# A change to a kernel

A Trainium2 kernel in Tile. Each change is traced through the code before it is run; then its result is given, and at the end why.

## The inputs

From the reference program:

~~~python
D_MODEL = 1024
BATCH = 1
SEQ = 256
DEPTH = 2
N_HEADS = 16
HEAD_DIM = D_MODEL // N_HEADS
N_KV_GROUPS = 4
HEADS_PER_GROUP = N_HEADS // N_KV_GROUPS
N_BRANCH = 3
CMP_LEN = 32
CMP_STRIDE = 16
CMP_HIDDEN = 4 * HEAD_DIM
SLC_LEN = 64
SLC_TOP_N = 16
WINDOW = 512
Q_BLOCK = 64
D_FF = 2816
CONV_WIDTH = 3
RMS_EPS = 1e-6
NEG_INF = -1e30
FORCE_SCORE = 1e30
kernel_name = "yoco_shortconv_nsa_macaron_trunk"
_drawn_inputs = setup_inputs
def setup_inputs(seed: int = 0) -> dict:
    key = jax.random.key(seed)
    ks = jax.random.split(key, 20)
    f32 = jnp.float32
    D = D_MODEL
    n_a = DEPTH // 2
    n_b = DEPTH - n_a
    kv_cols = N_BRANCH * 2 * N_KV_GROUPS * HEAD_DIM
    def dense(k, shape, fan_in):
        return jax.random.normal(k, shape, f32) * fan_in ** -0.5
    def small(k, shape, s):
        return jax.random.normal(k, shape, f32) * s
    return {
        "x": jax.random.normal(ks[0], (BATCH, SEQ, D), f32),
        "c": jax.random.normal(ks[1], (BATCH, D), f32),
        "ada_w": dense(ks[2], (DEPTH, D, 9 * D), D),
        "ada_b": small(ks[3], (DEPTH, 9 * D), 0.01),
        "norm_g": 1.0 + small(ks[4], (DEPTH, 3, 2, D), 0.05),
        "ffn_w_in": dense(ks[5], (DEPTH, 2, D, 2 * D_FF), D),
        "ffn_w_out": dense(ks[6], (DEPTH, 2, D_FF, D), D_FF),
        "a_w_in": dense(ks[7], (n_a, D, 3 * D), D),
        "a_conv": dense(ks[8], (n_a, CONV_WIDTH, D), CONV_WIDTH),
        "a_w_out": dense(ks[9], (n_a, D, D), D),
        "kv_norm_g": 1.0 + small(ks[10], (D,), 0.05),
        "kv_ada_w": dense(ks[11], (D, 2 * D), D),
        "kv_ada_b": small(ks[12], (2 * D,), 0.01),
        "kv_w": dense(ks[13], (D, kv_cols), D),
        "cmp_pos": small(ks[14], (2, CMP_LEN, HEAD_DIM), 0.1),
        "cmp_w1": dense(ks[15], (2, CMP_LEN * HEAD_DIM, CMP_HIDDEN), CMP_LEN * HEAD_DIM),
        "cmp_w2": dense(ks[16], (2, CMP_HIDDEN, HEAD_DIM), CMP_HIDDEN),
        "b_w_in": dense(ks[17], (n_b, D, N_HEADS * HEAD_DIM + N_BRANCH * N_HEADS), D),
        "b_w_out": dense(ks[18], (n_b, N_HEADS * HEAD_DIM, D), N_HEADS * HEAD_DIM),
    }
def setup_inputs(seed=0):
    import zlib
    import numpy as np
    out = dict(_drawn_inputs(seed))
    spreads = {}
    factors = {'ada_b': 2.838, 'kv_norm_g': 3.079, 'kv_ada_b': 8.0, 'cmp_pos': 9.158}
    for name, (base, spread) in spreads.items():
        noise = np.random.default_rng([zlib.crc32(name.encode()), seed]).standard_normal(out[name].shape)
        drawn = base * np.exp(spread * noise) if base else spread * noise
        out[name] = jnp.asarray(drawn.astype(out[name].dtype))
    for name, factor in factors.items():
        out[name] = (out[name] * factor).astype(out[name].dtype)
    return out
~~~

## The kernel

This version passes the check below.

~~~python
from contextlib import ExitStack
import numpy as np
import concourse.bass as bass
import concourse.tile as tile
from concourse import mybir
from concourse._compat import with_exitstack
F32 = mybir.dt.float32
F32R = mybir.dt.float32r
AF = mybir.ActivationFunctionType
OP = mybir.AluOpType
AX = mybir.AxisListType
D = 1024
S = 256
KC = 8
FC = 22
NH = 16
EPS = 1e-6
ADA = [(1, 0, 2), (4, 3, 5), (7, 6, 8), (10, 9, None), (19, 18, 11), (13, 12, 14), (16, 15, 17)]
class Trunk:
    RAW = 3
    UNITS = 6
    GEM = 3
    RATE_IN = (1.8, 1.5, 1.5, 1.5)
    RATE_OUT = (0.81, 0.75, 0.57, 0.75)
    RATE_0 = 0.7
    RATE_HEAD = 0.85
    RATE_CONV = 0.6
    RATE_OP = 0.0
    RATE_Q = 1.5
    def __init__(self, ctx, tc, aps, last_stage=6):
        self.tc, self.nc, self.a, self.last_stage = tc, tc.nc, aps, last_stage
        self.const = ctx.enter_context(tc.tile_pool(name="const", bufs=1))
        self.wp = ctx.enter_context(tc.tile_pool(name="wp", bufs=1))
        self.tmp = ctx.enter_context(tc.tile_pool(name="tmp", bufs=2))
        self.ps = ctx.enter_context(tc.tile_pool(name="ps", bufs=1, space=bass.MemoryType.PSUM))
        self.gem = ExitStack()
        self.gp = self.gem.enter_context(tc.tile_pool(name="gp", bufs=1))
        self.big = ctx.enter_context(ExitStack())
        ctx.enter_context(tc.manual_schedule())
    def w_init(self):
        a = self.a
        b = []
        for l in range(2):
            for s in range(2):
                if s == 1 and l == 0:
                    for p in range(4):
                        b += [(a["cu"][2 * p], 2), (a["cu"][2 * p + 1], 2), (a["bb"][p], 2)]
                    b += [(a["ao"][i], 2) for i in range(4)]
                if s == 1 and l == 1:
                    b += [(a["kvw"][i], 2) for i in range(6)]
                    b += [(a["bq"][i], 2) for i in range(4)]
                    b += [(a["bg"], 1)]
                    b += [(a["bo"][i], 2) for i in range(4)]
                b += [(a["wi"][l, s, f], 2) for f in range(0 if l or s else 3, FC)]
                b += [(a["wo"][l, s, d], 2) for d in range(11)]
        self.blocks = b
        self.units = [(i, u) for i, (_, n) in enumerate(b) for u in range(n)]
        self.raw, self.spl = {}, {}
        self.n_dma = self.n_spl = self.n_use = 0
    def w_dma(self, upto):
        while self.n_dma < min(upto, len(self.blocks)):
            src, n = self.blocks[self.n_dma]
            t = self.wp.tile([128, 2048], F32, name="raw", bufs=self.RAW)
            self.nc.sync.dma_start(t[:, :1024 if n == 1 else 2048], src)
            self.raw[self.n_dma] = t
            self.n_dma += 1
    def w_split(self, upto):
        nc = self.nc
        while self.n_spl < min(upto, len(self.units)):
            i, u = self.units[self.n_spl]
            self.w_dma(i + 1)
            raw = self.raw[i]
            hi = self.wp.tile([128, 1024], F32R, name="whi", bufs=self.UNITS)
            lo = self.wp.tile([128, 1024], F32R, name="wlo", bufs=self.UNITS)
            r = raw[:, u * 1024:u * 1024 + 1024]
            nc.scalar.activation(hi, r, AF.Copy)
            nc.vector.tensor_sub(lo, r, hi.bitcast(F32))
            self.spl[self.n_spl] = (hi, lo)
            self.n_spl += 1
            if u == self.blocks[i][1] - 1:
                self.raw.pop(i)
                self.w_dma(i + 1 + self.RAW)
    def w_take(self):
        i = self.n_use
        self.w_split(i + 1)
        self.n_use += 1
        return self.spl.pop(i)
    def w_ahead(self, more=0):
        self.w_split(self.n_use + self.UNITS - 1 + more)
    def g_init(self):
        o = []
        for sub in range(7):
            sc, sh, gt = ADA[sub]
            o += [((sc, k), (sh, k)) for k in range(KC)]
            if gt is not None:
                o += [((gt, k), (gt, k + 1)) for k in range(0, KC, 2)]
        self.g_order = o
        self.g_raw = {}
        self.n_gd = self.n_g = 0
        self.credit = 0.0
        self.g_hold = False
        self.g_count = dict.fromkeys(range(20), 0)
        self.g_done = set()
    def g_dma(self, upto):
        while self.n_gd < min(upto, len(self.g_order)):
            t = self.gp.tile([128, 2, D], F32, name="graw", bufs=self.GEM)
            self.nc.sync.dma_start(t, self.a["ada"][self.n_gd])
            self.g_raw[self.n_gd] = t
            self.n_gd += 1
    def g_step(self, n=1):
        nc = self.nc
        for _ in range(n):
            if self.n_g >= 2 * len(self.g_order):
                return
            q, h = divmod(self.n_g, 2)
            self.g_dma(q + 1)
            m, k = self.g_order[q][h]
            w = self.g_raw[q][:, h, :]
            nc.vector.scalar_tensor_tensor(w, w, 1.0, self.sc, op0=OP.mult, op1=OP.mult,
                                           accum_out=self.mod[:, m, k:k + 1])
            self.n_g += 1
            if h == 1:
                self.g_raw.pop(q)
                if not self.g_hold:
                    self.g_dma(q + 1 + self.GEM)
            self.g_count[m] += 1
            if self.g_count[m] == KC and m > 1:
                self.g_fin(m, 0, KC)
    def g_fin(self, m, k0, k1):
        nc = self.nc
        v = self.mod[:, m, k0:k1]
        nc.vector.tensor_add(v, v, self.modb[:, m, k0:k1])
        if m >= 18:
            if m == 19:
                nc.vector.scalar_tensor_tensor(v, v, 1.0, self.kvg[:, k0:k1], op0=OP.add, op1=OP.mult)
        else:
            l, r = divmod(m, 9)
            s, p = divmod(r, 3)
            if p == 1:
                nc.vector.scalar_tensor_tensor(v, v, 1.0, self.ng[:, l, s, 0, k0:k1], op0=OP.add, op1=OP.mult)
            elif p == 2:
                nc.vector.scalar_tensor_tensor(v, v, 1.0 if s == 1 else 0.5, self.ng[:, l, s, 1, k0:k1],
                                               op0=OP.mult, op1=OP.mult)
        self.g_done.add(m)
    def g_need(self, m):
        while m not in self.g_done:
            self.g_step()
    def pump(self, rate, more=-1):
        self.w_ahead(more)
        self.gem_pump(rate)
    def gem_pump(self, rate):
        self.credit += rate
        while self.credit >= 1:
            self.g_step()
            self.credit -= 1
    def mm3(self, out, wh, wl, xh, xl, start, stop):
        mm = self.nc.tensor.matmul
        mm(out, wh, xh, start=start, stop=False, skip_group_check=True)
        mm(out, wh, xl, start=False, stop=False, skip_group_check=True)
        mm(out, wl, xh, start=False, stop=stop, skip_group_check=True)
    def proj(self, hh, hl, n=1, nc_=2, each=None, out=None):
        out = out or [self.ps.tile([128, 2, S], F32, name="gu", bufs=4) for _ in range(n)]
        per = 4 if nc_ == 2 else 8
        i0 = self.n_use
        self.w_split(i0 + n * KC // per)
        self.n_use += n * KC // per
        for k0 in range(0, KC, per):
            un = [self.spl.pop(i0 + b * (KC // per) + k0 // per) for b in range(n)]
            for k in range(k0, k0 + per):
                for b in range(n):
                    for c in range(nc_):
                        at = ((k - k0) * nc_ + c) * 128
                        sl = slice(at, at + 128)
                        self.mm3(out[b][:, c, :], un[b][0][:, sl], un[b][1][:, sl], hh[:, k, :], hl[:, k, :],
                                 k == 0 and c == 0, k == KC - 1)
            if each:
                each()
        return out
    def tiny(self, name):
        return self.tmp.tile([128, 2], F32, name=name)
    def inverse(self, s, name, late=False):
        nc = self.nc
        q, v, iv, y, p, r = (self.tiny(n + name) for n in ("q", "v", "iv", "y", "p", "r"))
        nc.vector.tensor_scalar(v, s, 1.0 / D, EPS, op0=OP.mult, op1=OP.add)
        if late:
            nc.scalar.activation(q, v, AF.Sqrt)
        else:
            nc.scalar.activation(q, s, AF.Sqrt, bias=self.eps, scale=1.0 / D)
        nc.vector.reciprocal(iv, v)
        nc.vector.reciprocal(y, q)
        nc.vector.scalar_tensor_tensor(p, q, 0.5, iv, op0=OP.mult, op1=OP.mult)
        nc.vector.scalar_tensor_tensor(r, y, 0.5, p, op0=OP.mult, op1=OP.add)
        return r, iv
    def spread(self, r, tag):
        o = self.ps.tile([128, S], F32, name=tag, bufs=4 if tag == "gu" else 2)
        for h in range(2):
            self.nc.tensor.transpose(o[:, h * 128:h * 128 + 128], r[:, h:h + 1].to_broadcast([128, 128]), self.ident)
        return o
    def colsum(self, o, v, start, stop):
        for h in range(2):
            self.nc.tensor.matmul(o[:, h:h + 1], v[:, h * 128:h * 128 + 128], self.ones[:, 0:1],
                                  start=start and h == 0, stop=stop and h == 1, skip_group_check=True)
    def sum_x(self):
        nc = self.nc
        acc = self.tmp.tile([128, S], F32, name="sx", bufs=1)
        for k in range(KC):
            if k == 0:
                nc.scalar.activation(acc, self.x[:, k, :], AF.Square)
            else:
                q = self.tmp.tile([128, S], F32, name="e", bufs=12)
                nc.scalar.activation(q, self.x[:, k, :], AF.Square)
                nc.vector.tensor_add(acc, acc, q)
        self.sx_acc = acc
    def sum_x_fin(self):
        o = self.ps.tile([128, 2], F32, name="st", bufs=2)
        self.colsum(o, self.sx_acc, True, True)
        self.nc.vector.tensor_copy(self.sx, o)
    def make_t(self, k, ma, R):
        t = self.tmp.tile([128, S], F32, name="e", bufs=12)
        self.nc.vector.scalar_tensor_tensor(t, self.x[:, k, :], self.mod[:, ma, k:k + 1], R, op0=OP.mult, op1=OP.mult)
        return t
    def make_hi(self, k, mb, t, hh):
        self.nc.scalar.activation(hh[:, k, :], t, AF.Identity, bias=self.mod[:, mb, k:k + 1])
    def make_lo(self, k, mb, t, hh, hl):
        self.nc.vector.scalar_tensor_tensor(hl[:, k, :], t, self.mod[:, mb, k:k + 1], hh[:, k, :].bitcast(F32),
                                            op0=OP.add, op1=OP.subtract)
    def post_init(self, mg):
        self.mg = mg
        self.acc = {}
    def post_chunk(self, d, y):
        nc = self.nc
        st = {}
        for n in ("yy", "zz", "xz"):
            if d == 0:
                self.acc[n] = st[n] = self.tmp.tile([128, S], F32, name="a_" + n, bufs=1)
            else:
                st[n] = self.tmp.tile([128, S], F32, name="e", bufs=12)
        z = self.z[:, d, :]
        nc.scalar.activation(st["yy"], y, AF.Square)
        nc.scalar.activation(z, y, AF.Copy, scale=self.mod[:, self.mg, d:d + 1])
        nc.scalar.activation(st["zz"], y, AF.Square, scale=self.mod[:, self.mg, d:d + 1])
        nc.vector.tensor_mul(st["xz"], z, self.x[:, d, :])
        if 0 < d < KC - 1:
            for n in ("yy", "zz", "xz"):
                nc.vector.tensor_add(self.acc[n], self.acc[n], st[n])
        self.lastst = st
    def post_mid(self):
        yy = self.ps.tile([128, 2], F32, name="st", bufs=2)
        o = self.ps.tile([128, 4], F32, name="st", bufs=2)
        self.cs = {"yy": yy, "zz": o[:, 0:2], "xz": o[:, 2:4]}
        self.colsum(yy, self.acc["yy"], True, False)
    def post_finish(self, nxt, keep=False):
        nc = self.nc
        mm = nc.tensor.matmul
        cs = self.cs
        if nxt:
            self.colsum(cs["zz"], self.acc["zz"], True, False)
            self.wave = [self.ps.tile([128, 2, S], F32, name="gu", bufs=4) for _ in range(nxt[4])]
        self.colsum(cs["yy"], self.lastst["yy"], False, True)
        x, z = self.x, self.z
        if nxt:
            self.colsum(cs["xz"], self.acc["xz"], False, False)
            self.colsum(cs["zz"], self.lastst["zz"], False, False)
            self.colsum(cs["xz"], self.lastst["xz"], False, True)
        r, iv = self.inverse(cs["yy"], "1", True)
        R = self.spread(r, "gu")
        rz = {}
        def do_rz(k):
            if k < KC:
                rz[k] = self.tmp.tile([128, S], F32, name="e", bufs=12)
                nc.vector.tensor_mul(rz[k], z[:, k, :], R)
        def do_x(k):
            if k < KC:
                nc.vector.tensor_add(x[:, k, :], x[:, k, :], rz.pop(k))
        if not nxt:
            do_rz(0)
            for k in range(KC):
                do_rz(k + 1)
                do_x(k)
                nc.sync.dma_start(self.a["out"][:, k, :], x[:, k, :])
            return
        ma, mb, hh, hl = nxt[:4]
        a1, w, a2, a3 = (self.tiny(n) for n in ("a1", "wx", "a2", "a3"))
        nc.vector.tensor_mul(a1, iv, cs["zz"])
        nc.vector.scalar_tensor_tensor(a2, r, 2.0, cs["xz"], op0=OP.mult, op1=OP.mult)
        nc.vector.tensor_add(w, a1, self.sx)
        nc.vector.tensor_add(a3, a2, w)
        r2, _ = self.inverse(a3, "2")
        R2 = self.spread(r2, "y")
        do_rz(0)
        do_x(0)
        for k in range(KC):
            t = self.make_t(k, ma, R2)
            if k:
                self.make_hi(k, mb, t, hh)
                do_x(k + 1)
                do_rz(k + 2)
                self.make_lo(k, mb, t, hh, hl)
            else:
                nc.vector.tensor_scalar(hh[:, 0, :], t, self.mod[:, mb, 0:1], None, op0=OP.add)
                do_rz(1)
                self.make_lo(k, mb, t, hh, hl)
                do_x(1)
                do_rz(2)
            if k == 3 and nxt[4] == 3:
                self.w_ahead(1)
        if keep:
            self.R2 = self.tmp.tile([128, S], F32, name="R2", bufs=1)
            nc.scalar.activation(self.R2, R2, AF.Copy)
    def silu_table(self):
        t = self.tmp.tile([128, 1], F32, name="tbl")
        self.nc.scalar.activation(t, self.eps, AF.Silu)
    def sqrt_table(self):
        t = self.tmp.tile([128, 1], F32, name="tbl")
        self.nc.scalar.activation(t, self.eps, AF.Sqrt)
    def ffn(self, ia, fresh_x, nxt, kv=False):
        nc = self.nc
        hh, hl = self.hh, self.hl
        n = (0, 6, 9, 15).index(ia)
        if ia in (0, 15):
            hp = self.swap("hp")
            self.Hh = hp.tile([128, FC, S], F32R, name="Hh")
            self.Hl = hp.tile([128, FC, S], F32R, name="Hl")
        H, L = self.Hh, self.Hl
        hf = {}
        def evac_a(f, b):
            sg = self.tmp.tile([128, S], F32, name="e", bufs=12)
            hf[f] = self.tmp.tile([128, S], F32, name="e", bufs=12)
            nc.scalar.activation(sg, b[:, 0, :], AF.Silu)
            nc.vector.tensor_mul(hf[f], b[:, 1, :], sg)
        def evac_b(f):
            t = hf.pop(f)
            nc.scalar.activation(H[:, f, :], t, AF.Copy)
            nc.vector.tensor_sub(L[:, f, :], t, H[:, f, :].bitcast(F32))
        wave = self.proj(hh, hl, 3, out=self.wave) if ia else self.wave
        self.w_split(self.n_use + 3)
        self.g_dma(self.n_g // 2 + self.GEM)
        self.silu_table()
        if fresh_x:
            self.sum_x()
        pend = list(enumerate(wave))
        for f in range(3, FC):
            b = self.proj(hh, hl)[0]
            for q in pend:
                evac_a(*q)
                if f == 3:
                    evac_b(q[0])
            rate = self.RATE_IN[n] if ia or f > 8 else self.RATE_0
            self.gem_pump(rate / 2)
            self.w_ahead(-1)
            self.gem_pump(rate / 2)
            if f > 3:
                evac_b(f - 1)
            if fresh_x and f == 4:
                self.sum_x_fin()
            pend = [(f, b)]
        self.g_need(ia + 2)
        self.post_init(ia + 2)
        prev = None
        i = 0
        for d in range(8):
            y = self.ps.tile([128, S], F32, name="y", bufs=2)
            for f in range(FC):
                if i % 8 == 0:
                    wh, wl = self.w_take()
                sl = slice(i % 8 * 128, i % 8 * 128 + 128)
                self.mm3(y, wh[:, sl], wl[:, sl], H[:, f, :], L[:, f, :], f == 0, f == FC - 1)
                i += 1
                if f == 2:
                    if d == 0:
                        evac_a(*pend[0])
                        evac_b(FC - 1)
                        self.sqrt_table()
                    if prev:
                        self.post_chunk(*prev)
                        prev = None
                if i % 8 == 0:
                    self.pump(self.RATE_OUT[n] if d < 7 else 0, 0)
                if d == 7 and f == 13:
                    self.post_mid()
                if kv and f in (8, 16) and d < 4:
                    self.g_need(18)
                    k = 2 * d + f // 16
                    t = self.make_t(k, 19, self.R2)
                    self.make_hi(k, 18, t, hh)
                    self.make_lo(k, 18, t, hh, hl)
            prev = (d, y)
            if d == 5 and nxt:
                self.g_need(nxt[0])
                self.g_need(nxt[1])
        if kv:
            self.att_init()
            nxt = nxt and (*nxt, self.mh, self.ml, 1)
        self.post_chunk(*prev)
        self.post_finish(nxt, ia == 6)
    def conv(self, ia, nxt):
        nc = self.nc
        hh, hl = self.hh, self.hl
        H, L = self.Hh, self.Hl
        V = {}
        def gate(dc, b):
            cs = self.tmp.tile([128, S], F32, name="e", bufs=12)
            v = self.tmp.tile([128, 2 + S], F32, name="v", bufs=1)
            nc.scalar.activation(cs, b[:, 0, :], AF.Copy)
            nc.vector.memset(v[:, :2], 0.0)
            nc.vector.tensor_mul(v[:, 2:], b[:, 1, :], cs)
            y1 = self.tmp.tile([128, S], F32, name=("a_yy", "a_zz", "a_xz")[dc % 3], bufs=1)
            nc.vector.tensor_scalar(y1, v[:, 2:], self.cw[:, 2, dc:dc + 1], None, op0=OP.mult)
            nc.vector.scalar_tensor_tensor(y1, v[:, 1:1 + S], self.cw[:, 1, dc:dc + 1], y1, op0=OP.mult, op1=OP.add)
            nc.vector.scalar_tensor_tensor(y1, v[:, :S], self.cw[:, 0, dc:dc + 1], y1, op0=OP.mult, op1=OP.add)
            V[dc] = y1
        def out(p, b):
            m = [self.tmp.tile([128, S], F32, name="e", bufs=12) for _ in range(2)]
            for c in range(2):
                nc.vector.tensor_mul(m[c], b[:, c, :], V.pop(2 * p + c))
            for c in range(2):
                nc.scalar.activation(H[:, 2 * p + c, :], m[c], AF.Copy)
            return lambda: [nc.vector.tensor_sub(L[:, 2 * p + c, :], m[c], H[:, 2 * p + c, :].bitcast(F32))
                            for c in range(2)]
        def evac(i, b):
            p, q = divmod(i, 3)
            return gate(2 * p + q, b) if q < 2 else out(p, b)
        wave = self.proj(hh, hl, 3, out=self.wave)
        self.w_split(self.n_use + 3)
        self.sum_x()
        pend = list(enumerate(wave))
        for i in range(3, 12):
            b = self.proj(hh, hl)[0]
            then = [evac(*q) for q in pend]
            if i < 11:
                self.gem_pump(self.RATE_CONV)
            self.w_ahead(-1)
            for f in then:
                if f:
                    f()
            if i == 5:
                self.sum_x_fin()
            pend = [(i, b)]
        out(3, b)()
        self.sqrt_table()
        self.g_need(ia + 2)
        self.out_proj(H, L, ia + 2, nxt)
    def out_proj(self, H, L, mg, nxt):
        self.post_init(mg)
        prev = None
        i = 0
        for d in range(KC):
            y = self.ps.tile([128, S], F32, name="y", bufs=2)
            wh, wl = self.w_take()
            if prev:
                self.post_chunk(*prev)
            for k in range(KC):
                sl = slice(k * 128, k * 128 + 128)
                self.mm3(y, wh[:, sl], wl[:, sl], H[:, k, :], L[:, k, :], k == 0, k == KC - 1)
            self.pump(self.RATE_OP if d < 7 else 0, 0)
            if d == 5:
                self.g_need(nxt[0])
                self.g_need(nxt[1])
            prev = (d, y)
        self.post_mid()
        self.post_chunk(*prev)
        self.post_finish(nxt)
    def swap(self, name):
        self.big.close()
        return self.big.enter_context(self.tc.tile_pool(name=name, bufs=1))
    def att_init(self):
        nc, a = self.nc, self.a
        ap = self.ap = self.swap("ap")
        self.mh = ap.tile([128, KC, S], F32R, name="mh")
        self.ml = ap.tile([128, KC, S], F32R, name="ml")
        self.cst = ap.tile([128, a["cst"].shape[1]], F32, name="cst")
        nc.sync.dma_start(self.cst, a["cst"])
        self.w2 = ap.tile([128, 2, 192], F32, name="w2")
        nc.sync.dma_start(self.w2, a["w2"])
        cs = self.cst
        self.dist = cs[:, 0:256]
        self.biasc = cs[:, 256:768]
        self.rmask = cs[:, 768:776]
        self.someok = cs[:, 776:778]
        self.zb = self.z.rearrange("p k t -> p (k t)")
        self.KT = ap.tile([128, 2, 2, S], F32, name="KT")
        self.VN = ap.tile([128, 2, 2, S], F32, name="VN")
    def kv_proj(self):
        nc = self.nc
        hh, hl = self.hh, self.hl
        self.T2 = T2 = self.ap.tile([128, 2, 4, S], F32, name="q")
        self.g_hold = True
        left = 2 * self.n_gd - self.n_g
        for e in range(2):
            b = self.proj(hh, hl, out=self.wave[:1] if e == 0 else None)[0]
            kc = self.z[:, 2 * e:2 * e + 2, :]
            nc.scalar.activation(kc, b, AF.Copy)
            v = T2[:, e].rearrange("p (a h) t -> p a h t", h=2)
            nc.sync.dma_start(v[0:64, :, 0, :], kc[0:64])
            nc.sync.dma_start(v[0:64, :, 1, :], kc[64:128])
            nc.sync.dma_start(v[64:128, :, 0, 0:S - 1], kc[0:64, :, 1:])
            nc.sync.dma_start(v[64:128, :, 1, 0:S - 1], kc[64:128, :, 1:])
            self.w_ahead(-1)
            self.g_step(left // 3)
        self.w1 = []
        for br in range(2):
            b = self.proj(hh, hl)[0]
            nc.scalar.activation(self.KT[:, br], b, AF.Copy)
            self.w_ahead(-1)
            if br == 0:
                self.g_step(left - left // 3 * 2)
                self.w1_dma(3)
                self.sum_x()
        self.bT = [self.blocks_of(0), self.blocks_of(1)]
        for br in range(2):
            un = [self.w_take(), self.w_take()]
            for t in range(2):
                o = self.ps.tile([128, S], F32, name="y", bufs=2)
                ts = slice(t * 128, t * 128 + 128)
                for k in range(KC):
                    wh, wl = un[k // 4]
                    ws = slice(k % 4 * 256, k % 4 * 256 + 256)
                    mm = nc.tensor.matmul
                    mm(o, hh[:, k, ts], wh[:, ws], start=k == 0, stop=False)
                    mm(o, hl[:, k, ts], wh[:, ws], start=False, stop=False)
                    mm(o, hh[:, k, ts], wl[:, ws], start=False, stop=k == KC - 1)
                nc.scalar.activation(self.VN[:, t, br, :], o, AF.Copy)
            self.w_ahead(-1)
            if br == 0:
                self.sum_x_fin()
    def w1_dma(self, n):
        for i in range(len(self.w1), n):
            t = self.gp.tile([128, 2048], F32, name="graw", bufs=self.GEM)
            self.nc.sync.dma_start(t, self.a["w1"][i])
            self.w1.append(t)
    def blocks_of(self, e):
        at = 1024 * (1 - e)
        bT = self.zb[:, at:at + 960].rearrange("p (j g n) -> p j g n", j=16, g=4)
        for g in range(4):
            src = self.T2[:, e, g, :]
            ov = bass.AP(tensor=src.tensor, offset=src.offset, ap=[list(src.ap[0]), [2, 16], [16, 15]])
            self.nc.vector.tensor_add(bT[:, :, g, :], ov, self.pos[:, e, :, None].to_broadcast([128, 16, 15]))
        return bT
    def compress_a(self):
        nc = self.nc
        self.hid = []
        for e in range(2):
            bT = self.bT[e]
            o = self.ps.tile([128, S], F32, name="y", bufs=2)
            for i in range(2):
                w = self.w1[2 * e + i]
                for j in range(8):
                    jj = i * 8 + j
                    nc.tensor.matmul(o[:60], bT[:, jj].rearrange("p g n -> p (g n)"), w[:, j * 256:j * 256 + 256],
                                     start=jj == 0, stop=jj == 15)
                self.w1_dma(4)
            hd = self.tmp.tile([128, S], F32, name="e", bufs=12)
            nc.scalar.activation(hd[:60], o[:60], AF.Gelu_apprx_tanh)
            self.hid.append(hd)
        self.g_hold = False
        self.g_dma(self.n_g // 2 + self.GEM)
    def compress_b(self, q):
        nc = self.nc
        mm = nc.tensor.matmul
        hT = []
        for e in range(2):
            o = self.ps.tile([128, 2, 60], F32, name="st", bufs=2)
            for i in range(2):
                nc.tensor.transpose(o[:, i, :], self.hid[e][:60, i * 128:i * 128 + 128], self.ident[:60, :60])
            t = self.tmp.tile([128, 2, 60], F32, name="e", bufs=12)
            nc.vector.tensor_copy(t, o)
            hT.append(t)
        q(1)
        kp = self.ps.tile([128, 60], F32, name="st", bufs=2)
        for i in range(2):
            mm(kp, self.w2[:, i, 0:128], hT[0][:, i, :], start=i == 0, stop=i == 1)
        self.KC = self.ap.tile([128, 2, 32], F32, name="KC")
        nc.vector.memset(self.KC, 0.0)
        for h in range(2):
            p = slice(64 * h, 64 * h + 64)
            nc.vector.tensor_copy(self.KC[p, :, 16 * h:16 * h + 15],
                                  kp[p].rearrange("p (a h n) -> p a h n", a=2, h=2)[:, :, h, :])
        self.BD = self.ap.tile([128, 8, 128], F32, name="BD")
        rp = []
        vp = self.ps.tile([128, 2, 64], F32, name="st", bufs=2)
        for a in range(2):
            rep = self.tmp.tile([128, 2, 4, 32], F32, name="e", bufs=12)
            nc.vector.memset(rep, 0.0)
            for i in range(2):
                for h in range(2):
                    src = hT[1][:, i, (2 * a + h) * 15:(2 * a + h) * 15 + 15]
                    nc.vector.tensor_copy(rep[:, i, :, 16 * h:16 * h + 15], src[:, None, :].to_broadcast([128, 4, 15]))
            rp.append(rep)
        q(2)
        for a in range(2):
            for i in range(2):
                mm(vp[:, a, :], rp[a][:, i].rearrange("p c n -> p (c n)"), self.w2[:, i, 128:192],
                   start=a == 0 and i == 0, stop=a == 1 and i == 1, skip_group_check=True)
        for a in range(2):
            nc.vector.tensor_mul(self.BD[:, 4 * a:4 * a + 4].rearrange("p c (h d) -> p (c h) d", h=2),
                                 vp[:, a, None, :].to_broadcast([128, 8, 64]),
                                 self.rmask[:, :, None].to_broadcast([128, 8, 64]))
    def cmp_scores(self):
        nc = self.nc
        o = self.ps.tile([128, 2, 8, 32], F32, name="gu", bufs=4)
        for t in range(2):
            for c in range(8):
                nc.tensor.matmul(o[:, t, c, :], self.Q[:, c, t * 128:t * 128 + 128], self.KC[:, c // 4, :],
                                 start=t == 0 and c == 0, stop=t == 1 and c == 7, skip_group_check=True)
        self.co = o
    def cmp_soft(self):
        nc = self.nc
        o = self.co
        sf = self.zb[:, 1536:2048]
        s = sf.rearrange("p (a b) -> p a b", a=32)
        nc.vector.tensor_sub(sf, self.biasc, o.rearrange("p t c n -> p (t c n)"))
        m = self.tmp.tile([128, 32], F32, name="cm")
        l = self.tmp.tile([128, 32], F32, name="cl")
        nc.vector.tensor_reduce(m, s, axis=AX.X, op=OP.max)
        nc.vector.tensor_sub(s, s, m[:, :, None].to_broadcast([128, 32, 16]))
        nc.scalar.activation(sf, sf, AF.Exp)
        nc.vector.tensor_reduce(l, s, axis=AX.X, op=OP.add)
        nc.vector.tensor_scalar(l, l, 1e-30, None, op0=OP.max)
        nc.vector.reciprocal(m, l)
        nc.vector.tensor_mul(l.rearrange("p (t c) -> p t c", t=2), m.rearrange("p (t c) -> p t c", t=2), self.G[:, :, 0, :])
        for t in range(2):
            nc.vector.tensor_scalar(l[:, 16 * t:16 * t + 16], l[:, 16 * t:16 * t + 16], self.someok[:, t:t + 1], None, op0=OP.mult)
        nc.vector.tensor_mul(s, s, l[:, :, None].to_broadcast([128, 32, 16]))
        self.cp = sf
    def cmp_trans(self):
        nc = self.nc
        sf = self.cp
        pt = self.ps.tile([128, 2, S], F32, name="st", bufs=2)
        for t in range(2):
            for a in range(2):
                nc.tensor.transpose(pt[:, a, t * 128:t * 128 + 128], sf[:, (t * 2 + a) * 128:(t * 2 + a) * 128 + 128],
                                    self.ident)
        self.PcT = self.ap.tile([128, 2, S], F32, name="PcT")
        nc.scalar.activation(self.PcT, pt, AF.Copy)
    def q_proj(self, i):
        nc = self.nc
        if i == 0:
            self.Q = self.ap.tile([128, KC, S], F32, name="q")
        b = self.proj(self.mh, self.ml)[0]
        nc.scalar.activation(self.Q[:, 2 * i:2 * i + 2, :], b, AF.Copy, scale=-0.125)
        self.w_ahead(-1)
        self.gem_pump(self.RATE_Q)
    def gates(self):
        nc = self.nc
        b = self.proj(self.mh, self.ml, 1, 1)[0]
        g = self.tmp.tile([128, S], F32, name="e", bufs=12)
        nc.scalar.activation(g[:48], b[:48, 0, :], AF.Copy)
        o = self.ps.tile([128, 2, 48], F32, name="st", bufs=2)
        for t in range(2):
            nc.tensor.transpose(o[:, t, :], g[:48, t * 128:t * 128 + 128], self.ident[:48, :48])
        self.G = self.ap.tile([128, 2, 3, 16], F32, name="G")
        gv = self.G.rearrange("p t b h -> p t (b h)")
        nc.scalar.activation(gv, o, AF.Exp, scale=-1.0)
        nc.vector.tensor_scalar(gv, gv, 1.0, None, op0=OP.add)
        nc.vector.reciprocal(gv, gv)
    def heads(self):
        nc = self.nc
        mm = nc.tensor.matmul
        zb = self.zb
        st = {}
        def scores(i):
            c, h = divmod(i, 2)
            p = slice(64 * h, 64 * h + 64)
            s1 = self.ps.tile([128, 2, S], F32, name="gu", bufs=4)
            s0 = self.ps.tile([128, 2, 128], F32, name="gu", bufs=4)
            for br in range(2):
                mm(s1[:, br, :], self.Q[p, c, 128:256], self.KT[p, br, c // 4, :], start=br == 0, stop=br == 1,
                   skip_group_check=True)
            for br in range(2):
                mm(s0[:, br, :], self.Q[p, c, 0:128], self.KT[p, br, c // 4, 0:128], start=br == 0, stop=br == 1,
                   skip_group_check=True)
            st[i] = (s0, s1)
        def p_of(i):
            if i % 3 < 2:
                p = zb[:, i % 3 * 768:i % 3 * 768 + 768]
                return p[:, 512:].rearrange("p (b k) -> p b k", b=2), p[:, :512].rearrange("p (b k) -> p b k", b=2)
            p0 = self.tmp.tile([128, 2, 128], F32, name="p0", bufs=1)
            return p0, zb[:, 1536:].rearrange("p (b k) -> p b k", b=2)
        def bias(i):
            c, h = divmod(i, 2)
            head = (2 * (c // 4) + h) * 4 + c % 4
            st["b", i] = self.tmp.tile([128, S], F32, name="e", bufs=12)
            nc.scalar.activation(st["b", i], self.dist, AF.Copy, scale=2.0 ** (-8.0 * (head + 1) / NH))
        def soft_a(i):
            s0, s1 = st.pop(i)
            bs = st.pop(("b", i))
            mn = self.tmp.tile([128, 2, 2], F32, name="mn", bufs=4)
            l = self.tmp.tile([128, 2, 2], F32, name="ml", bufs=4)
            p0, p1 = p_of(i)
            for t, (s, p, b) in enumerate(((s0, p0, bs[:, 128:]), (s1, p1, bs))):
                for br in range(2):
                    nc.vector.tensor_tensor_reduce(p[:, br, :], s[:, br, :], b, 1.0, 3e38, OP.add, OP.min, mn[:, t, br:br + 1])
                    nc.scalar.activation(p[:, br, :], p[:, br, :], AF.Exp, bias=mn[:, t, br:br + 1], scale=-1.0,
                                         accum_out=l[:, t, br:br + 1])
            st[i] = (p0, p1, l)
        def soft_b(i):
            p0, p1, l = st[i]
            w = self.tmp.tile([128, 2, 2], F32, name="mw", bufs=4)
            nc.vector.reciprocal(w, l)
            nc.vector.tensor_mul(w, w, self.G[:, :, 1:3, i])
            for t, p in enumerate((p0, p1)):
                for br in range(2):
                    nc.vector.tensor_scalar(p[:, br, :], p[:, br, :], w[:, t, br:br + 1], None, op0=OP.mult)
        def trans(i):
            p0, p1, _ = st.pop(i)
            T = self.ap.tile([128, 2, 384], F32, name="pt", bufs=2)
            for br in range(2):
                o = self.ps.tile([128, 384], F32, name="st", bufs=2)
                nc.tensor.transpose(o[:, 0:128], p0[:, br, :], self.ident)
                nc.tensor.transpose(o[:, 128:256], p1[:, br, 0:128], self.ident)
                nc.tensor.transpose(o[:, 256:384], p1[:, br, 128:256], self.ident)
                if br == 0:
                    nc.scalar.activation(T[:, br, :], o, AF.Copy)
            st[i] = T
            return lambda: nc.vector.tensor_copy(T[:, 1, :], o)
        def pv(i):
            c, h = divmod(i, 2)
            T = st.pop(i)
            if h == 0:
                st["o"] = self.ps.tile([128, S], F32, name="y", bufs=2)
                mm(st["o"], self.BD[:, c, :], self.PcT[:, c // 4, :], start=True, stop=False, skip_group_check=True)
            o = st["o"][64 * h:64 * h + 64]
            g = 2 * (c // 4) + h
            for br in range(2):
                mm(o, self.VN[:, 0, br, g * 64:g * 64 + 64], T[:, br, 0:256], start=False, stop=False, skip_group_check=True)
                mm(o[:, 128:256], self.VN[:, 1, br, g * 64:g * 64 + 64], T[:, br, 256:384], start=False, stop=br == 1,
                   skip_group_check=True)
            return (c, st["o"]) if h else None
        def evac(c, o):
            nc.scalar.activation(self.hh[:, c, :], o, AF.Copy)
            nc.vector.tensor_sub(self.hl[:, c, :], o, self.hh[:, c, :].bitcast(F32))
        for i in range(3):
            bias(i)
        self.cmp_scores()
        scores(0)
        self.cmp_soft()
        soft_a(0)
        scores(1)
        soft_a(1)
        soft_b(0)
        scores(2)
        self.cmp_trans()
        done = None
        for i in range(NH):
            late = trans(i)
            if i + 1 < NH:
                soft_b(i + 1)
            if i + 2 < NH:
                soft_a(i + 2)
            late()
            if i + 3 < NH:
                bias(i + 3)
            if done:
                evac(*done)
            done = pv(i - 1) if i else None
            if i + 3 < NH:
                scores(i + 3)
            self.gem_pump(self.RATE_HEAD)
        if done:
            evac(*done)
        evac(*pv(NH - 1))
    def nsa(self, nxt):
        self.kv_proj()
        self.compress_a()
        self.q_proj(0)
        self.compress_b(self.q_proj)
        self.q_proj(3)
        self.gates()
        self.heads()
        self.sqrt_table()
        self.g_need(14)
        self.out_proj(self.hh, self.hl, 14, nxt)
    def run(self):
        nc, a = self.nc, self.a
        c = self.const
        self.w_init()
        self.g_init()
        self.x = c.tile([128, KC, S], F32, name="x")
        self.z = c.tile([128, KC, S], F32, name="z")
        self.hh = c.tile([128, KC, S], F32R, name="hh")
        self.hl = c.tile([128, KC, S], F32R, name="hl")
        self.sc = self.gp.tile([128, D], F32, name="sc")
        self.sx = c.tile([128, 2], F32, name="sxt")
        self.mod = c.tile([128, 20, 8], F32, name="mod")
        self.ones = c.tile([128, 128], F32, name="ones")
        self.eps = c.tile([128, 1], F32, name="eps")
        sm = c.tile([128, a["sm"].shape[1]], F32, name="sm")
        self.ident = sm[:, 320:448]
        cc = a["c"]
        nc.sync.dma_start(self.sc, bass.AP(tensor=cc.tensor, offset=cc.offset, ap=[[0, 128], [1, D]]))
        nc.sync.dma_start(self.x, a["x"])
        nc.sync.dma_start(sm, a["sm"])
        first = []
        def first_dma():
            t = self.wp.tile([128, 2048], F32, name="raw", bufs=self.RAW)
            nc.sync.dma_start(t[:, :1536], a["wf"][len(first)])
            first.append(t)
        self.g_dma(1)
        first_dma()
        self.g_dma(3)
        first_dma()
        self.modb = sm[:, 0:160].rearrange("p (m k) -> p m k", m=20)
        self.ng = sm[:, 160:256].rearrange("p (l s e k) -> p l s e k", l=2, s=3, e=2)
        self.kvg = sm[:, 256:264]
        self.cw = sm[:, 264:288].rearrange("p (t k) -> p t k", t=3)
        self.pos = sm[:, 288:320].rearrange("p (e j) -> p e j", e=2)
        nc.vector.memset(self.ones, 1.0)
        nc.vector.memset(self.eps, EPS)
        nc.scalar.activation(self.sc, self.sc, AF.Silu)
        one = c.tile([128, KC], F32, name="one")
        nc.vector.tensor_scalar(one, self.modb[:, 1, :], 1.0, None, op0=OP.add)
        self.sqrt_table()
        acc = [self.tmp.tile([128, S], F32, name="e", bufs=12) for _ in range(2)]
        for k in range(KC):
            q = acc[k] if k < 2 else self.tmp.tile([128, S], F32, name="e", bufs=12)
            nc.scalar.activation(q, self.x[:, k, :], AF.Square)
            if k > 1:
                nc.vector.tensor_add(acc[k % 2], acc[k % 2], q)
        o = self.ps.tile([128, 2], F32, name="st", bufs=2)
        for i in range(2):
            self.colsum(o, acc[i], i == 0, i == 1)
        self.g_step(1)
        nc.vector.tensor_copy(self.sx, o)
        self.g_step(1)
        R = self.spread(self.inverse(self.sx, "2")[0], "y")
        self.wave = [self.ps.tile([128, 2, S], F32, name="gu", bufs=4) for _ in range(3)]
        hs = {}
        def lo(k):
            nc.vector.tensor_sub(self.hl[:, k, :], hs.pop(k), self.hh[:, k, :].bitcast(F32))
        for k in range(KC):
            self.g_hold = k > 4
            if k:
                self.g_step(2)
            if k in (1, 4):
                first_dma()
            v = self.mod[:, 1, k:k + 1]
            nc.vector.scalar_tensor_tensor(v, v, one[:, k:k + 1], self.ng[:, 0, 0, 0, k:k + 1], op0=OP.add, op1=OP.mult)
            t = self.make_t(k, 1, R)
            v = self.mod[:, 0, k:k + 1]
            nc.vector.tensor_add(v, v, self.modb[:, 0, k:k + 1])
            h = hs[k] = self.tmp.tile([128, S], F32, name="e", bufs=12)
            nc.scalar.activation(h, t, AF.Identity, bias=v)
            nc.scalar.activation(self.hh[:, k, :], h, AF.Copy)
            for b in range(3):
                for c in range(2):
                    at = (k % 2 * 3 + b) * 256 + c * 128
                    nc.tensor.matmul(self.wave[b][:, c, :], first[k // 2][:, at:at + 128], h,
                                     start=k == 0 and c == 0, stop=k == KC - 1, skip_group_check=True)
            if k:
                lo(k - 1)
            if k == 4:
                self.w_dma(1)
            if k == 6:
                self.w_dma(2)
                self.g_dma(self.n_g // 2 + 1)
        lo(KC - 1)
        self.w_dma(3)
        self.g_hold = False
        self.g_done |= {0, 1}
        h = (self.hh, self.hl)
        n = self.last_stage
        self.ffn(0, False, (4, 3, *h, 3) if n > 1 else None)
        if n == 1: return
        self.conv(3, (7, 6, *h, 3) if n > 2 else None)
        if n == 2: return
        self.ffn(6, True, (10, 9, *h, 3) if n > 3 else None)
        if n == 3: return
        self.ffn(9, True, (13, 12) if n > 4 else None, kv=True)
        if n == 4: return
        self.nsa((16, 15, *h, 3) if n > 5 else None)
        if n == 5: return
        self.ffn(15, True, None)
@with_exitstack
def trunk_kernel(ctx, tc, aps, last_stage=6):
    t = Trunk(ctx, tc, aps, last_stage)
    t.run()
    t.big.close()
    t.gem.close()
def lay(inp):
    f = {n: np.asarray(v) for n, v in inp.items()}
    r = {}
    ca = np.ascontiguousarray
    r["x"] = ca(f["x"][0].T.reshape(KC, 128, S).transpose(1, 0, 2))
    r["c"] = ca(f["c"])
    ada = np.concatenate([f["ada_w"].transpose(0, 2, 1).reshape(18, D, D), f["kv_ada_w"].T.reshape(2, D, D)])
    ada = ada.reshape(20, KC, 128, D)
    blocks = []
    for sc, sh, gt in ADA:
        blocks.append(np.stack([ada[sc], ada[sh]], 2))
        if gt is not None:
            blocks.append(ada[gt].reshape(4, 2, 128, D).transpose(0, 2, 1, 3))
    r["ada"] = ca(np.concatenate(blocks))
    modb = np.concatenate([f["ada_b"].reshape(18, 8, 128), f["kv_ada_b"].reshape(2, 8, 128)])
    cols = [modb.reshape(160, 128), f["norm_g"].reshape(96, 128), f["kv_norm_g"].reshape(8, 128),
            f["a_conv"].reshape(24, 128), f["cmp_pos"].reshape(32, 128)]
    r["sm"] = ca(np.concatenate([*cols, np.eye(128, dtype=np.float32)]).T)
    def cols128(w):
        v = w.reshape(KC, 128, 4, 2, 128)
        return ca(v.transpose(2, 1, 3, 0, 4)).reshape(4, 128, 2048)
    def cols256(w, pairs):
        v = w.reshape(KC, 128, -1).transpose(1, 0, 2)
        return ca(np.stack([np.concatenate([v[:, :, o:o + 128] for o in p], -1) for p in pairs])).reshape(len(pairs), 128, 2048)
    F = FC * 128
    r["wi"] = np.stack([np.stack([cols256(f["ffn_w_in"][l, s], [(i * 128, F + i * 128) for i in range(FC)])
                                  for s in range(2)]) for l in range(2)])
    v = r["wi"][0, 0, :3].reshape(3, 128, 4, 2, 256)
    r["wf"] = ca(v.transpose(2, 1, 3, 0, 4)).reshape(4, 128, 1536)
    wo = f["ffn_w_out"].reshape(2, 2, FC, 128, 8, 128).transpose(0, 1, 4, 2, 3, 5).reshape(2, 2, 11, 16, 128, 128)
    r["wo"] = ca(wo.transpose(0, 1, 2, 4, 3, 5)).reshape(2, 2, 11, 128, 2048)
    aw = f["a_w_in"][0]
    r["cu"] = cols256(aw, [(D + i * 128, 2 * D + i * 128) for i in range(8)])
    r["bb"] = cols256(aw, [(i * 256, i * 256 + 128) for i in range(4)])
    r["ao"] = cols128(f["a_w_out"][0])
    kv = f["kv_w"]
    r["kvw"] = cols256(kv, [(o * 256, o * 256 + 128) for o in (0, 1, 2, 4, 3, 5)])
    r["w1"] = ca(f["cmp_w1"].reshape(2, 2, 8, 128, 256).transpose(0, 1, 3, 2, 4)).reshape(4, 128, 2048)
    w2 = f["cmp_w2"].reshape(2, 2, 128, 64)
    r["w2"] = ca(np.concatenate([w2[0], w2[0], w2[1]], -1).transpose(1, 0, 2))
    heads = [(2 * (c // 4) + h) * 4 + c % 4 for c in range(8) for h in range(2)]
    order = np.concatenate([np.arange(64) + 64 * h for h in heads])
    bw = f["b_w_in"][0]
    r["bq"] = cols256(bw[:, order], [(i * 256, i * 256 + 128) for i in range(4)])
    gates = np.zeros((D, 128), np.float32)
    gates[:, :48] = bw[:, [D + b * NH + h for b in range(3) for h in heads]]
    r["bg"] = ca(gates.reshape(KC, 128, 128).transpose(1, 0, 2)).reshape(128, 1024)
    r["bo"] = cols128(f["b_w_out"][0][order])
    r["cst"] = consts(heads)
    return r
def consts(heads):
    big = 1e32
    q = np.arange(128)[:, None]
    j = np.arange(256)[None, :]
    dist = np.where(j - 128 <= q, q + 128 - j, big).astype(np.float64)
    slope = 2.0 ** (-8.0 * (np.array(heads) + 1) / NH)
    t = np.arange(2)[None, :, None] * 128 + q[:, :, None]
    n = np.arange(16)[None, None, :]
    dc = t - (16 * n + 31)
    ok = (dc >= 0) & (n < 15)
    bc = np.where(ok[:, :, None, :], -slope[None, None, :, None] * dc[:, :, None, :], -1e30)
    row = np.arange(128)[:, None]
    ch = np.arange(8)[None, :]
    rm = row // 16 == ch
    parts = [dist, bc.reshape(128, 512), rm, ok.any(-1)]
    return np.ascontiguousarray(np.concatenate([p.astype(np.float32) for p in parts], 1))
def kernel(**inputs):
    import concourse.bacc as bacc
    from concourse.bass_utils import run_bass_kernel_spmd
    arrays = {f"in_{n}_dram": v for n, v in lay(inputs).items()}
    nc = bacc.Bacc("TRN2", target_bir_lowering=False, num_devices=1)
    aps = {n[3:-5]: nc.dram_tensor(n, v.shape, mybir.dt.from_np(v.dtype), kind="ExternalInput").ap()
           for n, v in arrays.items()}
    aps["out"] = nc.dram_tensor("out_0_dram", (128, KC, S), F32, kind="ExternalOutput").ap()
    with tile.TileContext(nc) as tc:
        trunk_kernel(tc, aps)
    r = run_bass_kernel_spmd(nc, [arrays], core_ids=[0])
    got = r.results[0]["out_0_dram"]
    return np.ascontiguousarray(got.transpose(2, 1, 0)).reshape(1, S, D)
~~~

## The check

Each version is built for the chip and then run in the instruction-level simulator with its race detector on. The run must end, and the outputs must be finite and agree with the reference within bounds. A version can fail by a data race, a semaphore race, a deadlock, NaN or inf, wrong values, a read of memory that it has not written, or a refusal by the build. The simulator fills memory that was never written with NaN and refuses most reads of bytes that still belong to an earlier tile. Tile gives a tile its slot at its first write; tiles of one tag take their slots in the order in which the code first writes them, while other ready work may be reordered; a deadlock over slots is found when the kernel is built.

## Change 1, to the kernel above

~~~diff
--- before.py
+++ after.py
@@ -250,6 +250,9 @@
         self.cs = {"yy": yy, "zz": o[:, 0:2], "xz": o[:, 2:4]}
         self.colsum(yy, self.acc["yy"], True, False)
     def post_finish(self, nxt, keep=False):
+        for _ in self.post_steps(nxt, keep):
+            pass
+    def post_steps(self, nxt, keep=False):
         nc = self.nc
         mm = nc.tensor.matmul
         cs = self.cs
@@ -263,7 +266,12 @@
             self.colsum(cs["zz"], self.lastst["zz"], False, False)
             self.colsum(cs["xz"], self.lastst["xz"], False, True)
         r, iv = self.inverse(cs["yy"], "1", True)
+        apart = nxt and not nxt[4]
+        if apart:
+            yield
         R = self.spread(r, "gu")
+        if apart:
+            R = self.keep(R, "R1")
         rz = {}
         def do_rz(k):
             if k < KC:
@@ -286,7 +294,14 @@
         nc.vector.tensor_add(w, a1, self.sx)
         nc.vector.tensor_add(a3, a2, w)
         r2, _ = self.inverse(a3, "2")
+        if apart:
+            yield
         R2 = self.spread(r2, "y")
+        if apart:
+            R2 = self.keep(R2, "R2")
+            yield
+            self.g_need(ma)
+            self.g_need(mb)
         do_rz(0)
         do_x(0)
         for k in range(KC):
@@ -304,9 +319,14 @@
                 do_rz(2)
             if k == 3 and nxt[4] == 3:
                 self.w_ahead(1)
+            if apart:
+                yield
         if keep:
-            self.R2 = self.tmp.tile([128, S], F32, name="R2", bufs=1)
-            nc.scalar.activation(self.R2, R2, AF.Copy)
+            self.R2 = self.keep(R2, "R2")
+    def keep(self, v, name):
+        t = self.tmp.tile([128, S], F32, name=name, bufs=1)
+        self.nc.scalar.activation(t, v, AF.Copy)
+        return t
     def silu_table(self):
         t = self.tmp.tile([128, 1], F32, name="tbl")
         self.nc.scalar.activation(t, self.eps, AF.Silu)
@@ -385,14 +405,15 @@
                     self.make_hi(k, 18, t, hh)
                     self.make_lo(k, 18, t, hh, hl)
             prev = (d, y)
-            if d == 5 and nxt:
+            if d == 5 and nxt and not kv:
                 self.g_need(nxt[0])
                 self.g_need(nxt[1])
+        self.post_chunk(*prev)
         if kv:
             self.att_init()
-            nxt = nxt and (*nxt, self.mh, self.ml, 1)
-        self.post_chunk(*prev)
-        self.post_finish(nxt, ia == 6)
+            self.steps = self.post_steps((*nxt, self.mh, self.ml, 0))
+        else:
+            self.post_finish(nxt, ia == 6)
     def conv(self, ia, nxt):
         nc = self.nc
         hh, hl = self.hh, self.hl
@@ -483,12 +504,15 @@
     def kv_proj(self):
         nc = self.nc
         hh, hl = self.hh, self.hl
+        step = lambda n=1: [next(self.steps, None) for _ in range(n)]
         self.T2 = T2 = self.ap.tile([128, 2, 4, S], F32, name="q")
+        self.BD = self.ap.tile([128, 8, 128], F32, name="BD")
         self.g_hold = True
         left = 2 * self.n_gd - self.n_g
         for e in range(2):
-            b = self.proj(hh, hl, out=self.wave[:1] if e == 0 else None)[0]
-            kc = self.z[:, 2 * e:2 * e + 2, :]
+            b = self.proj(hh, hl)[0]
+            step()
+            kc = self.BD[:, 4 * e:4 * e + 4].rearrange("p (a b) n -> p a (b n)", a=2)
             nc.scalar.activation(kc, b, AF.Copy)
             v = T2[:, e].rearrange("p (a h) t -> p a h t", h=2)
             nc.sync.dma_start(v[0:64, :, 0, :], kc[0:64])
@@ -500,13 +524,14 @@
         self.w1 = []
         for br in range(2):
             b = self.proj(hh, hl)[0]
+            if br == 0:
+                step()
             nc.scalar.activation(self.KT[:, br], b, AF.Copy)
             self.w_ahead(-1)
             if br == 0:
                 self.g_step(left - left // 3 * 2)
                 self.w1_dma(3)
-                self.sum_x()
-        self.bT = [self.blocks_of(0), self.blocks_of(1)]
+            step(2)
         for br in range(2):
             un = [self.w_take(), self.w_take()]
             for t in range(2):
@@ -521,8 +546,7 @@
                     mm(o, hh[:, k, ts], wl[:, ws], start=False, stop=k == KC - 1)
                 nc.scalar.activation(self.VN[:, t, br, :], o, AF.Copy)
             self.w_ahead(-1)
-            if br == 0:
-                self.sum_x_fin()
+            step(2)
     def w1_dma(self, n):
         for i in range(len(self.w1), n):
             t = self.gp.tile([128, 2048], F32, name="graw", bufs=self.GEM)
@@ -575,7 +599,6 @@
             p = slice(64 * h, 64 * h + 64)
             nc.vector.tensor_copy(self.KC[p, :, 16 * h:16 * h + 15],
                                   kp[p].rearrange("p (a h n) -> p a h n", a=2, h=2)[:, :, h, :])
-        self.BD = self.ap.tile([128, 8, 128], F32, name="BD")
         rp = []
         vp = self.ps.tile([128, 2, 64], F32, name="st", bufs=2)
         for a in range(2):
@@ -761,8 +784,11 @@
         evac(*pv(NH - 1))
     def nsa(self, nxt):
         self.kv_proj()
+        self.bT = [self.blocks_of(0), self.blocks_of(1)]
+        self.q_proj(0)
+        self.sum_x()
         self.compress_a()
-        self.q_proj(0)
+        self.sum_x_fin()
         self.compress_b(self.q_proj)
         self.q_proj(3)
         self.gates()
~~~

### Trace

1. The diff, hunk by hunk.
- `post_finish` drains a generator `post_steps`. When `nxt[4]` is 0 it yields after the first inverse, after the second inverse, after the copy of R2, and after each of the 8 `k`.
- `keep` copies a PSUM tile into a `tmp` tile, using tags "R1" (new) and "R2".
- `ffn`: `g_need(13)` and `g_need(12)` are skipped at `d == 5` for kv. `post_chunk` precedes `att_init`, and the generator is stored unstarted.
- `kv_proj`: BD is allocated early and stages `kc` in place of z. The steps are interleaved, and `sum_x`, `sum_x_fin` and `blocks_of` leave.
- `compress_b`: the allocation of BD is gone.
- `nsa`: the order becomes `blocks_of`, `q_proj(0)`, `sum_x`, `compress_a`, `sum_x_fin`.

2. Are there enough `next` calls? e=0 reaches yield 1. e=1 reaches yield 2 (R, a1 to a3, second inverse). KT br=0 reaches yield 3 (R2), and its `step(2)` gives k=0,1. KT br=1 gives k=2,3. The V loop gives k=4,5 and then k=6,7. `do_x(7)` runs at k=6, so x, `mh` and `ml` are complete before `q_proj(0)`, and only a false `if keep` remains.

3. Do the suspended operands survive? `yy` and `o` hold both "st" banks from `post_mid`. The only other "st" use nearby was `sum_x_fin`, now after `compress_a`. `lastst` holds "e" tiles, and nothing takes an "e" tile before yield 1. The `a_*` accumulators have no new tile either. `self.sx` is read at the second step and rewritten later by `sum_x_fin`. With `range(0)` the wave is empty, and `proj` allocates its own "gu" bank. R takes a "gu" bank and is copied at once; R2 takes a "y" bank and is copied at once. Eight banks in total remain.

4. BD staging. `BD[:, 4*e:4*e+4]` is [128,4,128], and the rearrange makes it [128,2,256], the shape of `b`. e=0 uses chunks 0..3 and e=1 uses 4..7. The DMAs into T2 read them, and the later `tensor_mul` into BD is ordered after those reads by tracked dependencies. z is now read by `do_rz` throughout `kv_proj`, while `blocks_of` writes `zb` only afterwards. T2 and Q share tag "q" with one slot: the last readers of T2 are in `blocks_of`, emitted before `q_proj(0)` writes Q. The largest offset read in T2 is 30+224=254, inside the written 0..254.

5. Space, in bytes per partition: const 35808, wp 73728, gp 28672, tmp 22496 with R1, ap 50368. The sum is 211072, against about 208 KiB. It fits with about 1,700 to spare. The hp pool (45056) is smaller than ap.

6. Does `g_need(13)` inside the generator ask for a "graw" slot after `w1_dma(3)` has filled all three? The step counts decide. `run` gives 2+14=16. ffn(0) adds 6*0.7+13*1.8+19*0.81=42.99, so 58. conv adds 4.8 (credit to 5.79), so 63, and `g_need(6)` brings 64 with credit 0.79. ffn(6) adds 28.5 and 14.25, so 107 with credit 0.54. ffn(9) adds 28.5 (136, credit 0.04) and 19*0.57=10.83, so 146 with credit 0.87. Modules 13 and 12 finish at quad 64, step 128. The need is already met, and no tile is asked for.

7. The same question for `q_proj(0)`, which ends with `self.gem_pump(self.RATE_Q)`. In `kv_proj`, `n_gd` is 76: the last pop has q=72, and `g_dma(q + 1 + self.GEM)` gives 76. So `left` = 152-146 = 6. The three `g_step` calls consume 2+2+2, hence `n_g` = 152 and every prefetched tile is gone. `g_hold` is True, so nothing is refilled. `w1_dma(3)` then writes w1[0], w1[1] and w1[2] into all three "graw" slots.

8. In `q_proj(0)` the credit is 0.87+1.5=2.37, so two `g_step` calls run. `n_g` = 152 is below 160, so they do not return early. For q=76, `self.g_dma(q + 1)` runs with `n_gd` = 76 and creates a fourth "graw" tile with an immediate DMA. `g_hold` guards only the prefetch after `pop`, not this call. No slot is free: the readers of w1[0] are the matmuls of `compress_a`, which the new `nsa` writes after `q_proj(0)`. Before the change `compress_a` came first, reset `g_hold`, and called `g_dma` after those matmuls.

9. Can later work free the slot? The first eight matmuls of `compress_a` read bT (VectorE work before this `g_step`), w1[0], and a "y" bank freed by the VN copies. Per engine no data cycle appears, so a scheduler that passes PE work around the blocked DMA could continue. The kernel is under `tc.manual_schedule()`, however, so the written order is what is scheduled. There, the DMA needs a release that belongs to instructions after it. The printed lines do not show whether that mode lets another engine run past a blocked first write. The neighbouring streams (`w_split`, `w_dma`, `g_dma`, `w1_dma(4)`, `first_dma`) ask for a slot only after its last reader has been emitted.

10. `sum_x` after `q_proj(0)` reads the finished x, and `sum_x_fin` finds both "st" banks released after yield 2. bT in `zb` is read by `compress_a` before `cmp_soft` rewrites columns 1536 and up. These close.

11. Forecast: numerics, banks and space hold. The one serious place is the fourth "graw" tile requested in `q_proj(0)` while three w1 tiles await later readers. The likely first failure is a slot deadlock found at build. The remaining doubt is whether the scheduler may run the `compress_a` matmuls past the blocked DMA.

Verdict before the run: it deadlocks (chance of passing: 35 in 100).

### Result

The version passed the check.

## Why change 1 passed

A near version deadlocked:

~~~text
DeadlockException: Deadlock detected!
Tile raw_9036 (needed by I-9037, InstDMACopy from kernel.py::64) is waiting for a slot of tag 'raw' (without tag= or offset=, a tile's tag is its name) of pool 'wp' (bufs=3); all of that tag's slots are held by raw_8814, raw_8890, raw_8966.
Tile q_8977 (needed by I-9027, InstActivation from kernel.py::663) is waiting for a slot of tag 'q' (without tag= or offset=, a tile's tag is its name) of pool 'ap' (bufs=1); all of that tag's slots are held by q_8484.
If the tiles on a line above must be live at the same time, raise bufs= for their tag or give some of them another tag.
  line 979, in kernel: with tile.TileContext(nc) as tc:
~~~

From that version to this one:

~~~diff
--- before.py
+++ after.py
@@ -785,6 +785,6 @@
     def nsa(self, nxt):
         self.kv_proj()
+        self.bT = [self.blocks_of(0), self.blocks_of(1)]
         self.q_proj(0)
-        self.bT = [self.blocks_of(0), self.blocks_of(1)]
         self.sum_x()
         self.compress_a()
~~~

T2 and `self.Q` share tag "q" of `ap`, which has one slot. T2's last readers are the VectorE adds in `blocks_of`, so `self.bT = [self.blocks_of(0), self.blocks_of(1)]` must precede `self.q_proj(0)`, as here.

The near version swaps them. Its message shows the Q copy, I-9027, waiting for the slot held by q_8484, which is T2, the only other tile of that tag. By the code, the ScalarE work of `w_ahead(-1)` follows that copy. Its VectorE `tensor_sub` needs `hi`, and `blocks_of` stands behind that subtraction. The splits stop, which fits raw_9036 waiting on three held raw tiles.

The same line also feeds the second tight place. `gem_pump` in `q_proj(0)` asks for a fourth "graw" tile while w1[0..2] hold all three. VectorE then waits at that `g_step`, but bT is already written. The first eight matmuls of `compress_a` need only bT, w1[0] and a "y" bank, so TensorE runs them and frees w1[0]. w1[3] is requested afterwards and takes the next slot to come free: the fourth tile's, whose two `g_step` readers are already emitted, or w1[1]'s, once TensorE has read it.

The deciding rule comes from code and message: a slot wait is harmless when the release is reachable without passing the blocked instruction on any engine's written order.

On a chip. No chip run of this version is shown, and a pass in the simulator leaves that open.

The trace in hindsight. The forecast was wrong. Step 9 went wrong: it found that "no data cycle appears", then let `tc.manual_schedule()` turn a release emitted later into a likely deadlock. It left open whether one written order binds all engines, and weighed the forecast as if it did. The setting says that other ready work may be reordered, and the blocked DMA and `g_step` sit on the sync queue and VectorE, while the releasing matmuls sit on TensorE. Following each engine's order to w1[0]'s last reader would have closed the question.

The counts behind it recount correctly: `n_g` 146 with credit 0.87, `left` 6, 152 steps done, 160 in all, and the space sum 211072. Step 4 did find the order that protects tag "q", but treated it as a short remark and did not see that it decides the case. The fourth "graw" request of steps 7 and 8 does stand in the passing version, as a wait that ends.

To carry over. When a change under `tc.manual_schedule()` moves a slot request ahead of the old tile's last reader, follow each engine's written order from the blocked instruction: it deadlocks if the releasing reader of every tile that holds a slot of that tag stands behind it, directly or through another engine, and only waits if one such reader's engine and inputs are free.
